# A change to a kernel

A Trainium2 kernel in Tile. Each change is traced through the code before it is run; then its result is given, and at the end why.

## The inputs

From the reference program:

~~~python
D_MODEL = 1024
BATCH = 1
SEQ = 512
DEPTH = 2
N_META = 16
CHUNK = 128
NORM_EPS = 1e-6
SSD_HEADS = 4
SSD_HEAD_DIM = 64
SSD_WIDTH = SSD_HEADS * SSD_HEAD_DIM
SSD_GROUPS = 2
SSD_STATE = 128
SSD_CONV = 4
SSD_CONV_CH = SSD_WIDTH + 2 * SSD_GROUPS * SSD_STATE
SSD_IN = SSD_WIDTH + SSD_CONV_CH + SSD_HEADS
RWKV_HEADS = 4
RWKV_HEAD_DIM = 64
RWKV_WIDTH = RWKV_HEADS * RWKV_HEAD_DIM
RWKV_DECAY_RANK = 64
RWKV_A_RANK = 64
RWKV_GATE_RANK = 128
RWKV_IN = 3 * RWKV_WIDTH + RWKV_DECAY_RANK + RWKV_A_RANK + RWKV_GATE_RANK
RWKV_GN_EPS = 64e-5
LRU_BLOCKS = 4
LRU_BLOCK_DIM = 64
LRU_WIDTH = LRU_BLOCKS * LRU_BLOCK_DIM
LRU_CONV = 4
LRU_C = 8.0
LRU_IN = 2 * LRU_WIDTH
RET_HEADS = 4
RET_QK_DIM = 32
RET_V_DIM = 64
RET_WIDTH = RET_HEADS * RET_V_DIM
RET_IN = 2 * RET_HEADS * RET_QK_DIM + 2 * RET_WIDTH
RET_GN_EPS = 1e-5
ROPE_BASE = 10000.0
MIX_IN = SSD_IN + RWKV_IN + LRU_IN + RET_IN
MIX_WIDTH = SSD_WIDTH + RWKV_WIDTH + LRU_WIDTH + RET_WIDTH
~~~

The reference program's inputs, by name, type and shape:

~~~text
x: float32 [1, 512, 1024]
meta_tokens: float32 [16, 1024]
pre_mix_norm: float32 [2, 1024]
post_mix_norm: float32 [2, 1024]
pre_ffn_norm: float32 [2, 1024]
post_ffn_norm: float32 [2, 1024]
w_in: float32 [2, 1024, 3332]
w_out: float32 [2, 1024, 1024]
ssd_conv_w: float32 [2, 4, 768]
ssd_conv_b: float32 [2, 768]
ssd_dt_bias: float32 [2, 4]
ssd_a_log: float32 [2, 4]
ssd_d: float32 [2, 4]
ssd_norm_w: float32 [2, 256]
rwkv_mu: float32 [2, 1024]
rwkv_w0: float32 [2, 256]
rwkv_w2: float32 [2, 64, 256]
rwkv_a0: float32 [2, 256]
rwkv_a2: float32 [2, 64, 256]
rwkv_g2: float32 [2, 128, 256]
rwkv_k_k: float32 [2, 256]
rwkv_k_a: float32 [2, 256]
rwkv_r_k: float32 [2, 4, 64]
rwkv_ln_w: float32 [2, 256]
rwkv_ln_b: float32 [2, 256]
lru_conv_w: float32 [2, 4, 256]
lru_conv_b: float32 [2, 256]
lru_wa: float32 [2, 4, 64, 64]
lru_ba: float32 [2, 256]
lru_wx: float32 [2, 4, 64, 64]
lru_bx: float32 [2, 256]
lru_lambda: float32 [2, 256]
ret_gn_w: float32 [2, 256]
ffn_w_gate: float32 [2, 1024, 2816]
ffn_w_up: float32 [2, 1024, 2816]
ffn_w_down: float32 [2, 2816, 1024]
~~~

## The kernel

This version passes the check below. Parts that the changes do not touch are left out, as marked.

~~~python
from collections import deque
from contextlib import ExitStack
import numpy as np
import concourse.bass as bass
import concourse.tile as tile
from concourse import mybir
from concourse._compat import with_exitstack
F32 = mybir.dt.float32
F32R = mybir.dt.float32r
I32 = mybir.dt.int32
AF = mybir.ActivationFunctionType
ALU = mybir.AluOpType
AX = mybir.AxisListType
PSUM = bass.MemoryType.PSUM
D = 1024
KD = 8
T = 528
NMETA = 16
DEPTH = 2
FT = 22
HALF = ((0, 264), (264, 264))
CHUNKS = ((0, 128), (128, 128), (256, 128), (384, 128), (512, 16))
NORM_EPS = 1e-6
RWKV_GN_EPS = 64e-5
RET_GN_EPS = 1e-5
UW = 540
_RW, _LR, _RE = 1028, 2052, 2564
IN_TILES = {
    "lat": _RW + 768, "k0": _RW + 256, "r0": _RW, "v0": _RW + 512,
    "k1": _RW + 384, "r1": _RW + 128, "v1": _RW + 640, "glat": _RW + 896,
    "rq": _RE, "rk": _RE + 128, "rv0": _RE + 256, "rv1": _RE + 384,
    "x0": 256, "x1": 384, "B0": 512, "B1": 640, "C0": 768, "C1": 896,
    "lx0": _LR, "lg0": _LR + 256, "lx1": _LR + 128, "lg1": _LR + 384,
    "rg0": _RE + 512, "rg1": _RE + 640, "z0": 0, "z1": 128,
}
IN_ORDER = list(IN_TILES)
NU_IN = len(IN_ORDER)
UNITS = NU_IN + 8 + 2 * FT + FT
Y_ORDER = ["rwkv0", "rwkv1", "lru0", "lru1", "ret0", "ret1", "ssd0", "ssd1"]
COLS = {}
NCOL = 0
for _n, _c in (
    ("pre_mix", 8), ("post_mix", 8), ("pre_ffn", 8), ("post_ffn", 8),
    ("sconv", 24), ("sconv_b", 6), ("s_d", 2), ("s_nw", 2),
    ("mu", 8), ("w0", 2), ("a0", 2), ("k_k", 2), ("k_a", 2), ("r_k", 2), ("ln_w", 2), ("ln_b", 2),
    ("lconv", 8), ("lconv_b", 2), ("ba", 2), ("bx", 2), ("lam", 2), ("gn_w", 2),
    ("dtb", 4), ("alog", 4),
):
    COLS[_n] = (NCOL, _c)
    NCOL += _c
def constants():
    p = np.arange(128)
    out = {}
    out["ident"] = np.eye(128)
    blk = (p[:, None] // 64 == p[None, :] // 64).astype(np.float64)
    out["blk64"] = blk
    out["cent"] = np.eye(128) - blk / 64
    s, t = p[:, None] % 64, p[None, :] % 64
    strict, incl = (s < t).astype(np.float64)[:, :64], (s <= t).astype(np.float64)[:, :64]
    out["gmask"] = np.concatenate([incl, strict, strict, incl], axis=1)
    c = np.arange(32)
    row = p % 64
    for b in (8, 16, 32):
        m = (row[:, None] // (2 * b) == c[None, :] // b) & (row[:, None] % (2 * b) >= b)
        out[f"lev{b}"] = m.astype(np.float64)
    out["bm8"] = (row[:, None] // 8 == np.arange(64)[None, :] // 8).astype(np.float64)
    out["id8"] = (row[:, None] % 8 == np.arange(8)[None, :]).astype(np.float64)
    out["tri"] = (p[:, None] <= p[None, :]).astype(np.float64)
    out["trirev"] = (p[:, None] > p[None, :]).astype(np.float64)
    out["negm"] = np.where(p[:, None] <= p[None, :], 0.0, -1e30)
    reset = np.ones((128, T))
    reset[:, ::64] = 0.0
    lg = np.log1p(-np.exp2(-5.0 - np.arange(4)))
    sc = 32.0 ** -0.5
    rel = p[None, :] - p[:, None]
    dec = np.where(rel[:, None, :] >= 0, np.exp(np.maximum(rel, 0)[:, None, :] * lg[None, :, None]), 0.0) * sc
    out["decT"] = dec.reshape(128, 512)
    hd = p // 32
    out["qdec"] = np.exp((p[None, :] + 1) * lg[hd][:, None])
    out["kdec"] = np.exp((127 - p)[:, None] * lg[hd][None, :]) * sc
    out["rblk"] = (hd[:, None] == (np.arange(256) // 64)[None, :]).astype(np.float64)
    out["hmask"] = (hd[:, None] == np.arange(4)[None, :]).astype(np.float64)
    out["gC"] = np.exp(128 * lg[hd])[:, None]
    half = 16
    freqs = (np.float32(10000.0) ** (-np.arange(half, dtype=np.float32) / np.float32(half))).astype(np.float32)
    ang = (np.arange(T, dtype=np.float32)[None, :] * freqs[p % 16][:, None]).astype(np.float32).astype(np.float64)
    rope = np.stack([np.cos(ang), np.sin(ang) * np.where(p % 32 < 16, -1.0, 1.0)[:, None], reset], axis=1)
    off, n = {}, 0
    for k, v in out.items():
        off[k] = (n, v.shape[1])
        n += v.shape[1]
    return np.concatenate([np.asarray(v, np.float32) for v in out.values()], axis=1), off, np.asarray(rope, np.float32)
CONST, COFF, ROPE = constants()
@with_exitstack
def trunk(ctx, tc, hT, wstream, wdt, cols, lora, lruw, const, rope, out, dbg=None):
    nc = tc.nc
    V, S, G, PE = nc.vector, nc.scalar, nc.gpsimd, nc.tensor
    dbg = dbg or {}
    cpool = ctx.enter_context(tc.tile_pool(name="cpool", bufs=1))
    wraw = ctx.enter_context(tc.tile_pool(name="wraw", bufs=3))
    whl = ctx.enter_context(tc.tile_pool(name="whl", bufs=3))
    ap = ctx.enter_context(tc.tile_pool(name="ap", bufs=16))
    up = ctx.enter_context(tc.tile_pool(name="up", bufs=NU_SLOTS))
    small = ctx.enter_context(tc.tile_pool(name="small", bufs=2))
    dram = ctx.enter_context(tc.tile_pool(name="dram", bufs=1, space=bass.MemoryType.DRAM))
    psb = ctx.enter_context(tc.tile_pool(name="psb", bufs=3, space=PSUM))
    psr = ctx.enter_context(tc.tile_pool(name="psr", bufs=3, space=PSUM))
    psm = ctx.enter_context(tc.tile_pool(name="psm", bufs=2, space=PSUM))
    ident = cpool.tile([128, 128], F32, name="ident")
    cst = cpool.tile([128, CONST.shape[1] - 128], F32, name="cst")
    def C(name, a=0, b=None):
        o, w = COFF[name]
        return cst[:, o - 128 + a : o - 128 + (w if b is None else b)]
    blk64 = C("blk64")
    id64 = cpool.tile([128, 64], F32, name="id64")
    ones = cpool.tile([128, 128], F32, name="ones")
    V.memset(ones, 1.0)
    eps_c = cpool.tile([128, 1], F32, name="eps_c")
    V.memset(eps_c, NORM_EPS)
    uid = [0]
    def nm(s):
        uid[0] += 1
        return f"{s}_{uid[0]}"
    def mx(shape=(128, 512)):
        return psm.tile(list(shape), F32, tag="mx", name=nm("mx"))
    def mxr(shape=(128, 512)):
        return psr.tile(list(shape), F32, tag="r", name=nm("mr"))
    def U(name, dt=F32, w=T):
        t = up.tile([128, UW], dt, tag="u", name=nm(name))
        return t[:, :w]
    def stt(eng, out, in0, scalar, in1, op0, op1):
        eng.scalar_tensor_tensor(out=out, in0=in0, scalar=scalar, in1=in1, op0=op0, op1=op1)
    def tt(eng, out, in0, in1, op):
        eng.tensor_tensor(out=out, in0=in0, in1=in1, op=op)
    def ts(eng, out, in0, s1, s2, op0, op1):
        eng.tensor_scalar(out=out, in0=in0, scalar1=s1, scalar2=s2, op0=op0, op1=op1)
    def mul(eng, out, a, b):
        tt(eng, out, a, b, ALU.mult)
    def add(eng, out, a, b):
        tt(eng, out, a, b, ALU.add)
    def sub(eng, out, a, b):
        tt(eng, out, a, b, ALU.subtract)
    def behind(after):
        stack = ExitStack()
        for a in after:
            stack.enter_context(tc.issue_after(a.ins))
        return stack
    last_hilo = []
    def hilo(hi, lo, src):
        last_hilo[:] = (S.copy(out=hi, in_=src), V.tensor_tensor(out=lo, in0=src, in1=hi.bitcast(F32), op=ALU.subtract))
    def rsqrt_small(v, n, m):
        r = small.tile([128, 32], F32, tag="rs_r", name=nm("rs_r"))[:n, :m]
        t = small.tile([128, 32], F32, tag="rs_t", name=nm("rs_t"))[:n, :m]
        hm = small.tile([128, 32], F32, tag="rs_h", name=nm("rs_h"))[:n, :m]
        ts(V, r.bitcast(I32), v.bitcast(I32), -0.5, float(0x5F3759DF), ALU.mult, ALU.add)
        V.tensor_scalar(out=hm, in0=v, scalar1=-0.5, scalar2=None, op0=ALU.mult)
        for _ in range(3):
            mul(V, t, r, r)
            mul(V, t, t, hm)
            stt(V, r, t, 1.5, r, ALU.add, ALU.mult)
        return r
    def softplus_small(x, n, m):
        tl = lambda s: small.tile([128, 32], F32, tag="sp_" + s, name=nm("sp"))[:n, :m]
        e, y, y2, p = tl("e"), tl("y"), tl("y2"), tl("p")
        S.activation(out=e, in_=x, func=AF.Abs)
        S.activation(out=e, in_=e, func=AF.Exp, scale=-1.0)
        V.tensor_scalar(out=y, in0=e, scalar1=2.0, scalar2=None, op0=ALU.add)
        V.reciprocal(out=y, in_=y)
        mul(V, y, y, e)
        mul(V, y2, y, y)
        V.tensor_scalar(out=p, in0=y2, scalar1=1.0 / 17, scalar2=None, op0=ALU.mult)
        for d in (15, 13, 11, 9, 7, 5, 3):
            stt(V, p, p, 1.0 / d, y2, ALU.add, ALU.mult)
        stt(V, p, p, 1.0, y, ALU.add, ALU.mult)
        V.tensor_scalar(out=y, in0=x, scalar1=0.0, scalar2=None, op0=ALU.max)
        o = small.tile([128, 32], F32, tag="sp_o", name=nm("sp_o"))[:n, :m]
        stt(V, o, p, 2.0, y, ALU.mult, ALU.add)
        return o
    class Stream:
        LA = 2
        def __init__(self):
            self.raw, self.q, self.extra = {}, deque(), {}
            self.nd = self.ns = self.ng = 0
        def dma(self):
            if self.nd < DEPTH * UNITS:
                r = wraw.tile([128, 1024], F32, tag="raw", name=nm("raw"))
                nc.sync.dma_start(out=r, in_=wstream[self.nd])
                self.raw[self.nd] = r
                self.nd += 1
        def split(self, after=()):
            with behind(after):
                self._split()
        def _split(self):
# ... lines 194 to 200 left out
            hi = pool.tile([128, 8, 128], F32R, tag="whi", name=nm("whi"), bufs=bufs)
            lo = pool.tile([128, 8, 128], F32R, tag="wlo", name=nm("wlo"), bufs=bufs)
# ... lines 203 to 206 left out
        def get(self):
            while self.ns <= self.ng + self.LA and self.ns < DEPTH * UNITS:
                self.split()
            self.ng += 1
            return self.q.popleft()
    W = Stream()
    def rstd_bc(accs, n, keep=None, prior=None):
        m = 88 if n % 88 == 0 else 128
        nch = n // m
        pc = mx()
        for c in range(nch):
            for i, acc in enumerate(accs):
                PE.matmul(pc[:m, c : c + 1], lhsT=acc[:, m * c : m * c + m], rhs=ones[:, 0:1], start=i == 0, stop=i == len(accs) - 1)
        if keep is None:
            rc = small.tile([128, 4], F32, tag="rc", name=nm("rc"))[:m, :nch]
        else:
            rc = keep[:m, 0, :nch]
        ms = pc[:m, :nch]
        if prior is not None:
            mul(V, rc, ms, prior[:m, 1, :nch])
            ms = rc
        S.activation(out=rc, in_=ms, func=AF.Sqrt, scale=1.0 / D, bias=eps_c[:m])
        V.reciprocal(out=rc, in_=rc)
        if prior is not None:
            mul(V, rc, rc, prior[:m, 0, :nch])
        if keep is not None:
            mul(V, keep[:m, 1, :nch], rc, rc)
        pr = mx()
        for c in range(nch):
            PE.matmul(pr[:, m * c : m * c + m], lhsT=rc[:, c : c + 1].to_broadcast([m, 128]), rhs=ident[:m, :m], start=True, stop=True)
        return pr[:, :n]
    class SumSq:
        def __init__(self, n):
            self.n, self.acc, self.cnt = n, None, 0
        def add(self, srcs):
            sq = pair_tile("sq", self.n)
            if isinstance(srcs, (list, tuple)):
                for a, src in enumerate(srcs):
                    S.activation(out=sq[:, a, :], in_=src, func=AF.Square)
            else:
                self.last = S.activation(out=sq, in_=srcs, func=AF.Square)
            self.merge(sq)
        def merge(self, sq):
            sq = sq.rearrange("p a b -> p (a b)")
            if self.cnt == 0:
                self.acc = sq
            else:
                add(V, self.acc, self.acc, sq)
            self.cnt += 1
        def rstd(self, **kw):
            w = self.acc.shape[1]
            return rstd_bc([self.acc[:, a : a + self.n] for a in range(0, w, self.n)], self.n, **kw)
    def pair(name, n, where=None):
        if where is up:
            t = up.tile([128, UW], F32R, tag="u", name=nm(name))
        else:
            t = (where or ap).tile([128, 528], F32R, tag="act", name=nm(name))
        t = t[:, 0 : 2 * n].rearrange("p (a b) -> p a b", a=2)
        return t[:, 0, :], t[:, 1, :]
    def split_half(name, src, n, pool=None):
        hi, lo = pair(name, n, pool)
        hilo(hi, lo, src)
        return hi, lo
    def norm_half(hs, n, wcol, ss, first=False):
        r = ss.rstd()
        res = []
        for k in range(KD):
            if k % 2 == 0:
                t = pair_tile("hnf", n)
            stt(V, t[:, k % 2, :], hs[k // 2][:, k % 2, :], wcol[:, k : k + 1], r, ALU.mult, ALU.mult)
            res.append(split_half("hn", t[:, k % 2, :], n))
            if first and k in (3, 7):
                W.split(tuple(last_hilo))
        return res
    def scaled_parts(t, n, wcol, k):
        hi, lo = pair("hn", n)
        S.activation(out=hi, in_=t, func=AF.Copy, scale=wcol[:, k : k + 1])
        stt(V, lo, t, wcol[:, k : k + 1], hi.bitcast(F32), ALU.mult, ALU.subtract)
        return hi, lo
    def pair_tile(name, n):
        return U(name, w=2 * n).rearrange("p (a b) -> p a b", a=2)
    def load_h(src, s, n, engines=(nc.sync,), tile=pair_tile):
        hs = [tile("h", n) for _ in range(KD // 2)]
        for k, t in enumerate(hs):
            engines[k % len(engines)].dma_start(out=t, in_=src[:, 2 * k : 2 * k + 2, s : s + n])
        return hs
    def big(ps, wt, acts, first, last):
        m = len(wt)
        for i, ((whi, wlo), (ahi, alo)) in enumerate(zip(wt, acts)):
            PE.matmul(ps, lhsT=whi, rhs=ahi, start=first and i == 0, stop=False)
            PE.matmul(ps, lhsT=whi, rhs=alo, start=False, stop=False)
            PE.matmul(ps, lhsT=wlo, rhs=ahi, start=False, stop=last and i == m - 1)
    def bank(n, i=0):
        return (psb.tile([128, 512], F32, tag="big", name=nm("pb")) if i == 0 else mxr())[:, :n]
    def product(w, acts, n, i=0):
        ps = bank(n, i)
        big(ps, [(w[0][:, k, :], w[1][:, k, :]) for k in range(KD)], acts, True, True)
        return ps
    colt = []
    def P(l, name, a=0, b=None):
        o, w = COLS[name]
        return colt[l][:, o + a : o + (w if b is None else b)]
    h_first = [load_h(hT, *HALF[0], engines=(nc.sync,))]
    for l in range(DEPTH):
        colt.append(cpool.tile([128, NCOL], F32, name=f"cols{l}"))
# ... lines 312 to 320 left out
    def first_norm(i):
        ss = SumSq(HALF[i][1])
        for t in h_first[i]:
            ss.add(t)
        if i == 0:
            W.split((ss.last,))
        hn[i] = norm_half(h_first[i], HALF[i][1], P(0, "pre_mix"), ss, i == 0)
    warm = cpool.tile([128, 1], F32, name="warm")
    S.activation(out=warm, in_=eps_c, func=AF.Sqrt)
# ... lines 330 to 333 left out
    with behind(first_hilo):
        lam_in = cpool.tile([128, 4], F32, name="lam_in")
        for l in range(DEPTH):
            V.tensor_scalar(out=lam_in[:, 2 * l : 2 * l + 2], in0=P(l, "lam"), scalar1=-1.0, scalar2=None, op0=ALU.mult)
        sp8 = cpool.tile([128, 4], F32, name="sp8")
        V.tensor_scalar(out=sp8, in0=softplus_small(lam_in, 128, 4), scalar1=8.0, scalar2=None, op0=ALU.mult)
        nsp8 = cpool.tile([128, 4], F32, name="nsp8")
        V.tensor_scalar(out=nsp8, in0=sp8, scalar1=-1.0, scalar2=None, op0=ALU.mult)
        der = []
        for l in range(DEPTH):
            d = {}
            def tl(name, w):
                return cpool.tile([128, w], F32, name=f"{name}{l}")
# ... lines 347 to 355 left out
    def tok_stats(y, n, var, c, tag):
        sq = small.tile([128, 256], F32, tag=tag, name=nm("gn_sq"), bufs=1)[:n]
        S.activation(out=sq, in_=y, func=AF.Square)
        V.tensor_reduce(out=var[:n, c, :], in_=sq.rearrange("p (h e) -> p h e", h=4), axis=AX.X, op=ALU.add)
    def gn_scale(var, eps):
        f = var.rearrange("p a b -> p (a b)")
        ts(V, f, f, 1.0 / 64, eps, ALU.mult, ALU.add)
        return rsqrt_small(f, 128, 20)
    def layer(l, halves, second, y_out):
        d = der[l]
        Pl = lambda name, a=0, b=None: P(l, name, a, b)
        lctx = ExitStack()
        cp = lctx.enter_context(tc.tile_pool(name=f"mix{l}", bufs=1))
        def finish(name, yf):
            k = Y_ORDER.index(name)
            for i, (s, n) in enumerate(halves):
                y_out[i][k] = split_half("y", yf[:, s : s + n], n)
        def proj_half(w, i, evac, b=0):
            s, n = HALF[i]
            evac(product(w, hn[i], n, b), s, n)
        def proj(evac):
            w = W.get()
            for i in range(2):
                proj_half(w, i, evac)
        def copy_to(dst, func=AF.Copy):
            return lambda ps, s, n: S.activation(out=dst[:, s : s + n], in_=ps, func=func)
        spilled, live = {}, {}
        def spill(name, func=AF.Copy):
            t = U("sp_" + name)
            proj(copy_to(t, func))
            dst = dram.tile([128, T], F32, name=nm("spill"))
            nc.sync.dma_start(out=dst, in_=t)
            spilled[name] = dst
        def keep(name, func=AF.Copy):
            live[name] = U(name)
            proj(copy_to(live[name], func))
        def fetch(name):
            if name in live:
                return live[name]
            t = U(name + "f")
            nc.sync.dma_start(out=t, in_=spilled[name])
            return t
        mu_idx = {"r0": 0, "r1": 1, "k0": 2, "k1": 3, "v0": 4, "v1": 5, "lat": 6, "glat": 7}
        rw = {}
        lora_t = cp.tile([128, 512], F32, tag="lora", name=nm("lora"))
        with behind(first_hilo):
            nc.scalar.dma_start(out=lora_t, in_=lora[l])
        edge = cp.tile([128, 8], F32, tag="edge", name=nm("edge"))
# ... lines 404 to 408 left out
            def f(ps, s, n):
                tmp = rw["tmp"]()[:, 0 : n + 1]
                S.activation(out=tmp[:, 1 : n + 1], in_=ps, func=AF.Copy, scale=mu)
                if s == 0:
                    V.memset(tmp[:, 0:1], 0.0)
                    S.copy(out=edge[:, i : i + 1], in_=tmp[:, n : n + 1])
                else:
                    S.copy(out=tmp[:, 0:1], in_=edge[:, i : i + 1])
                stt(V, dst[:, s : s + n], ps, omu, tmp[:, 0:n], ALU.mult, ALU.add)
            return f
        def rwkv_lat():
            S.activation(out=rw["lat"][0:64], in_=rw["lat"][0:64], func=AF.Tanh)
        def rwkv_reset(pp):
            rw["reset"] = pp.tile([128, T], F32, tag="reset", name=nm("reset"), bufs=1)
            nc.scalar.dma_start(out=rw["reset"], in_=rope[:, 2])
        def slots(t, j, i0, i1):
            for c, i in ((0, i0), (1, i1)):
                yield (t[:, j, 0:4, c, i, :],
                       lambda x, c=c: x[:, 0:512].rearrange("p (a b c) -> p a b c", a=4, b=2)[:, :, c, :],
                       lambda x, o, c=c: x[:, 0:520].rearrange("p (a b c) -> p a b c", a=4, b=2)[:, :, c, o : o + 64])
            yield t[:, j, 4, 0, i0, 0:16], lambda x: x[:, 512:528], lambda x, o: x[:, 520 + o : 536 + o]
        def rwkv_decays(pp, js):
            lat = rw["lat"]
            for j in js:
                rw[f"ld{j}"], rw[f"a{j}"] = (pp.tile([128, UW], F32, tag="pre", name=nm(x))[:, :T] for x in ("ld", "a"))
                for s, n in HALF:
                    for rows, dst, b in ((slice(0, 64), rw[f"ld{j}"], "w0"), (slice(64, 128), rw[f"a{j}"], "a0")):
                        ps = mxr()[:, :n]
                        PE.matmul(ps, lhsT=lora_t[rows, 128 * j : 128 * j + 128], rhs=lat[rows, s : s + n], start=True, stop=True)
                        S.activation(out=dst[:, s : s + n], in_=ps, func=AF.Sigmoid, bias=Pl(b, j, j + 1))
        def rwkv_pre(j, pp):
            Up = lambda name, w=T: pp.tile([128, UW], F32, tag="pre", name=nm(name))[:, :w]
# ... lines 441 to 450 left out
            nr = small.tile([128, 12], F32, tag="kk_n", name=nm("kk_n"))[:88]
# ... lines 452 to 484 left out
        def rwkv_bonus(j):
            r, k, v = rw[f"r{j}"], rw[f"k{j}"], rw[f"v{j}"]
            stt(V, r, r, Pl("r_k", j, j + 1), k, ALU.mult, ALU.mult)
            bv_t[j] = cp.tile([128, T], F32, tag="bv", name=nm("bv"), bufs=2)
            for s, n in HALF:
                ps = mxr()[:, :n]
                PE.matmul(ps, lhsT=blk64, rhs=r[:, s : s + n], start=True, stop=True)
                mul(V, bv_t[j][:, s : s + n], ps, v[:, s : s + n])
            S.activation(out=bv_t[j], in_=bv_t[j], func=AF.Identity, bias=Pl("ln_b", j, j + 1))
        def token_major(cp, tag, n=5):
            t = cp.tile([128, n, 256], F32, tag=tag, name=nm("yc"))
            return [t[:, c, :] for c in range(n)]
        def rwkv_core(rp):
            core = lambda name, shape, bufs=1: rp.tile(shape, F32, tag="rc_" + name, name=nm(name), bufs=bufs)
            AR, BK, PC = rw["AR"], rw["BK"], rw["PC"]
# ... lines 500 to 502 left out
            var = cp.tile([128, 5, 4], F32, tag="rc_var", name=nm("var"))
# ... lines 504 to 511 left out
            for p in range(5):
# ... lines 513 to 526 left out
                RZ = core("RZ", [128, 2, 4, 128])
                BT = core("BT", [128, 2, 4, 64])
# ... lines 529 to 531 left out
                GM = []
# ... lines 533 to 613 left out
                QT = core("QT", [128, 2, 2, 64])
                GT = core("GT", [128, 2, 2, 64])
# ... lines 616 to 666 left out
                m = small.tile([128, 4], F32, tag="gn_m", name=nm("gn_m"))[:nt]
# ... lines 668 to 693 left out
        def conv(name, wname, bname, i):
            xp = U(name + "p", w=T + 3)
            V.memset(xp[:, 0:3], 0.0)
            proj(lambda ps, s, n: S.copy(out=xp[:, 3 + s : 3 + s + n], in_=ps))
            t = U(name + "c")
            w = Pl(wname, 4 * i, 4 * i + 4)
            S.activation(out=t, in_=xp[:, 0:T], func=AF.Identity, scale=w[:, 0:1], bias=Pl(bname, i, i + 1))
            for q in range(1, 4):
                stt(V, t, xp[:, q : q + T], w[:, q : q + 1], t, ALU.mult, ALU.add)
            return t
        def ssd_conv(name, i):
            t = conv(name, "sconv", "sconv_b", i)
            S.activation(out=t, in_=t, func=AF.Silu)
            sd[name] = t
        def ssd_dt(cp):
            w4 = cp.tile([128, KD, 4], F32, tag="wdt", name=nm("wdt"))
            w8 = cp.tile([128, KD, 8], F32R, tag="wdt8", name=nm("wdt8"))
# ... lines 711 to 713 left out
            raw = U("dtraw")[0:8]
            for i, (s, n) in enumerate(HALF):
                ps = mx()[0:8, :n]
                for k in range(KD):
                    for q in range(2):
                        PE.matmul(ps, lhsT=w8[:, k, :], rhs=hn[i][k][q], start=k == 0 and q == 0, stop=k == KD - 1 and q == 1)
                V.tensor_copy(raw[:, s : s + n], ps)
            pt = mx()
            for c, (t0, n) in enumerate(CHUNKS):
                PE.transpose(pt[:n, 8 * c : 8 * c + 8], raw[:, t0 : t0 + n], ident[0:8, 0:8])
            tl = lambda name, k=5: cp.tile([128, k, 4], F32, tag=name, name=nm(name))
            dt, lo = tl("dt"), tl("dtlo")
            V.memset(dt[:, 4, :], 0.0)
            V.memset(lo[:, 4, :], 0.0)
            for t, o in ((dt, 0), (lo, 4)):
                V.tensor_copy(t[:, 0:4, :], pt[:, 0:32].rearrange("p (a b) -> p a b", b=8)[:, :, o : o + 4])
                V.tensor_copy(t[0:16, 4, :], pt[0:16, 32 + o : 36 + o])
            add(V, dt, dt, lo)
            add(V, dt, dt, Pl("dtb").unsqueeze(1).to_broadcast([128, 5, 4]))
            f = lambda x: x.rearrange("p a b -> p (a b)")
            V.tensor_copy(f(dt), softplus_small(f(dt), 128, 20))
            dta = tl("dta")
            mul(V, dta, dt, d["A"].unsqueeze(1).to_broadcast([128, 5, 4]))
            pa = mx()
            PE.matmul(pa[:, 0:16], lhsT=C("tri"), rhs=f(dta)[:, 0:16], start=True, stop=True)
            PE.matmul(pa[0:16, 16:20], lhsT=C("tri")[0:16, 0:16], rhs=f(dta)[0:16, 16:20], start=True, stop=True)
# ... lines 740 to 749 left out
        def ssd_core(cp):
            core = lambda name, shape, bufs=1: cp.tile(shape, F32, tag="sc_" + name, name=nm(name), bufs=bufs)
            h4 = lambda x: x.rearrange("p (h e) -> p h e", h=4)
            St = None
            yf = [cp.tile([128, T], F32, tag="syf", name=nm("syf"), bufs=2) for _ in range(2)]
            for c, (t0, n) in enumerate(CHUNKS):
                tk = slice(t0, t0 + n)
                tail = c == 4
                pt = mx()
                for i, name in enumerate(("x0", "x1") if tail else ("x0", "x1", "B0", "B1")):
                    PE.transpose(pt[:n, 128 * i : 128 * i + 128], sd[name][:, tk], ident)
                xdt = core("xdt", [128, 4, 64])
                tt(V, xdt[:n], h4(pt[:n, 0:256]), sd["dt"][:n, c, :].unsqueeze(2).to_broadcast([n, 4, 64]), ALU.mult)
                if not tail:
                    Bt = core("Bt", [128, 256])
                    S.copy(out=Bt, in_=pt[:, 256:512])
                    xdd = core("xdd", [128, 4, 64])
                    tt(G, xdd, xdt, sd["dec"][:, c, :].unsqueeze(2).to_broadcast([128, 4, 64]), ALU.mult)
                pb = mx()
                for h in range(4):
                    PE.matmul(pb[:, 128 * h : 128 * h + n], lhsT=sd["dta"][:n, c, h : h + 1].to_broadcast([n, 128]),
                              rhs=C("tri")[:n, :n], start=True, stop=True)
                pc = mx()
                for g in range(2):
                    PE.matmul(pc[:n, 128 * g : 128 * g + n], lhsT=sd[f"B{g}"][:, tk], rhs=sd[f"C{g}"][:, tk], start=True, stop=True)
                L = core("L", [128, 4, 128])
                for h in range(4):
                    stt(V, L[:n, h, :n], pb[:n, 128 * h : 128 * h + n], sd["acs"][:n, c, h : h + 1], C("negm")[:n, :n],
                        ALU.subtract, ALU.min)
                S.activation(out=L[:n, :, :n], in_=L[:n, :, :n], func=AF.Exp)
                for g in range(2):
                    tt(V, L[:n, 2 * g : 2 * g + 2, :n], L[:n, 2 * g : 2 * g + 2, :n],
                       pc[:n, 128 * g : 128 * g + n].unsqueeze(1).to_broadcast([n, 2, n]), ALU.mult)
                py = mx()
                for h in range(4):
                    PE.matmul(py[:n, 64 * h : 64 * h + 64], lhsT=L[:n, h, :n], rhs=xdt[:n, h, :], start=True, stop=True)
                ysb = core("ysb", [128, 256])
                if St is None:
                    S.copy(out=ysb[:n], in_=py[:n, 0:256])
                else:
                    for g in range(2):
                        PE.matmul(py[:n, 256 + 128 * g : 384 + 128 * g], lhsT=sd[f"C{g}"][:, tk], rhs=St[:, 2 * g : 2 * g + 2, :],
                                  start=True, stop=True)
                    tt(V, h4(ysb[:n]), h4(py[:n, 256:512]), sd["ea"][:n, c, :].unsqueeze(2).to_broadcast([n, 4, 64]), ALU.mult)
                    add(V, ysb[:n], ysb[:n], py[:n, 0:256])
                if not tail:
                    pS = mx()
                    for g in range(2):
                        PE.matmul(pS[:, 128 * g : 128 * g + 128], lhsT=Bt[:, 128 * g : 128 * g + 128],
                                  rhs=xdd[:, 2 * g : 2 * g + 2, :], start=True, stop=True)
                    Sn = core("S", [128, 4, 64], 2)
                    if St is None:
                        S.copy(out=Sn, in_=h4(pS[:, 0:256]))
                    else:
                        for h in range(4):
                            stt(V, Sn[:, h, :], St[:, h, :], sd["tot"][:, c, h : h + 1], pS[:, 64 * h : 64 * h + 64], ALU.mult, ALU.add)
                    St = Sn
                pt2 = mx()
                for j in range(2):
                    PE.transpose(pt2[:, 128 * j : 128 * j + n], ysb[:n, 128 * j : 128 * j + 128], ident[:n, :n])
                    stt(V, yf[j][:, tk], sd[f"x{j}"][:, tk], Pl("s_d", j, j + 1), pt2[:, 128 * j : 128 * j + n], ALU.mult, ALU.add)
            sd["yf"] = yf
        def ssd_final():
            yf = sd["yf"]
            for j in range(2):
                z = fetch(f"z{j}")
                mul(V, yf[j], yf[j], z)
                sq = UL("ssq")
                S.activation(out=sq, in_=yf[j], func=AF.Square)
                pc = mx()
                for q in range(6):
                    PE.matmul(pc[:88, q : q + 1], lhsT=sq[:, 88 * q : 88 * q + 88], rhs=ones[:, 0:1], start=True, stop=True)
                v = small.tile([128, 8], F32, tag="ss_v", name=nm("ss_v"))[:88, 0:6]
                ts(V, v, pc[:88, 0:6], 1.0 / 128, NORM_EPS, ALU.mult, ALU.add)
                r = rsqrt_small(v, 88, 6)
                for i, (s, n) in enumerate(HALF):
                    ps = mx()[:, :n]
                    for q in range(3):
                        e = 3 * i + q
                        PE.matmul(ps[:, 88 * q : 88 * q + 88], lhsT=r[:, e : e + 1].to_broadcast([88, 128]), rhs=ident[:88, :88],
                                  start=True, stop=True)
                    stt(V, yf[j][:, s : s + n], yf[j][:, s : s + n], Pl("s_nw", j, j + 1), ps, ALU.mult, ALU.mult)
                finish(f"ssd{j}", yf[j])
        lr = {}
        def lru_w(cp):
            lr["w"] = cp.tile([128, 4, 128], F32, tag="lruw", name=nm("lruw"))
            with behind(first_hilo):
                nc.scalar.dma_start(out=lr["w"], in_=lruw[l])
        def lru_x(j):
            lr[j] = conv(f"lx{j}", "lconv", "lconv_b", j)
        def lru_core(j):
            xc = lr[j]
            tr, ti = UL("ltr"), UL("lti")
            for s, n in HALF:
                for i, (dst, b) in enumerate(((tr, "ba"), (ti, "bx"))):
                    ps = mxr()[:, :n]
                    PE.matmul(ps, lhsT=lr["w"][:, 2 * i + j, :], rhs=xc[:, s : s + n], start=True, stop=True)
                    S.activation(out=dst[:, s : s + n], in_=ps, func=AF.Sigmoid, bias=Pl(b, j, j + 1))
            th, a2 = UL("lth"), UL("la2")
            S.activation(out=th, in_=tr, func=AF.Tanh, scale=d["sp8"][:, j : j + 1])
            S.activation(out=tr, in_=tr, func=AF.Exp, scale=d["nsp8"][:, j : j + 1])
            S.activation(out=a2, in_=tr, func=AF.Square)
            stt(V, a2, a2, 1.0, th, ALU.add, ALU.mult)
            S.activation(out=a2, in_=a2, func=AF.Sqrt)
            mul(V, ti, ti, xc)
            mul(V, ti, ti, a2)
            V.tensor_tensor_scan(out=xc, data0=tr, data1=ti, initial=0.0, op0=ALU.mult, op1=ALU.add)
        def lru_y(j):
            gb = fetch(f"lg{j}")
            mul(V, lr[j], lr[j], gb)
        re = {}
        def ret_tables():
            re["cos"], re["sin"] = U("cos"), U("sin")
            nc.scalar.dma_start(out=re["cos"], in_=rope[:, 0])
            nc.scalar.dma_start(out=re["sin"], in_=rope[:, 1])
        def ret_rope(name):
            sw = fetch(name)
            t, o = U(name + "c"), U(name)
            mul(V, t, sw, re["cos"])
            V.stream_shuffle(out=o, in_=sw, mask=[(i + 16) % 32 for i in range(32)])
            mul(V, o, o, re["sin"])
            add(V, o, o, t)
            re[name] = o
            return t
        def ret_q():
            qd = ret_rope("rq")
            mul(V, qd[:, 0:512].rearrange("p (a b) -> p a b", a=4), re["rq"][:, 0:512].rearrange("p (a b) -> p a b", a=4),
                C("qdec").unsqueeze(1).to_broadcast([128, 4, 128]))
            mul(V, qd[:, 512:528], re["rq"][:, 512:528], C("qdec", 0, 16))
            re["qd"] = qd
        def ret_core(cp):
            core = lambda name, shape, bufs=1: cp.tile(shape, F32, tag="re_" + name, name=nm(name), bufs=bufs)
            h4 = lambda x: x.rearrange("p (h e) -> p h e", h=4)
            var = core("var", [128, 5, 4], 1)
            V.memset(var, 1.0)
            yc = token_major(cp, "re_yc")
            v = [fetch("rv0"), fetch("rv1")]
            R = None
            for c, (t0, n) in enumerate(CHUNKS):
                tk = slice(t0, t0 + n)
                tail = c == 4
                pt = mx()
                for j in range(2):
                    PE.matmul(pt[:n, 128 * j : 128 * j + 128], lhsT=v[j][:, tk], rhs=C("cent"), start=True, stop=True)
                if not tail:
                    PE.transpose(pt[:n, 256:384], re["rk"][:, tk], ident)
                vt = core("vt", [128, 256])
                S.copy(out=vt[:n], in_=pt[:n, 0:256])
                qx = core("qx", [128, 4, 128])
                tt(V, qx[:, :, :n], re["rq"][:, tk].unsqueeze(1).to_broadcast([128, 4, n]),
                   C("hmask").unsqueeze(2).to_broadcast([128, 4, n]), ALU.mult)
                psc = mx().rearrange("p (h t) -> p h t", h=4)
                PE.matmul(psc[:n, :, :n], lhsT=re["rk"][:, tk], rhs=qx[:, :, :n], start=True, stop=True)
                sc = core("sc", [128, 4, 128])
                mul(V, sc[:n, :, :n], psc[:n, :, :n], C("decT").rearrange("p (h t) -> p h t", h=4)[:n, :, :n])
                py = mx()
                if R is not None:
                    PE.matmul(py[:n, 0:256], lhsT=re["qd"][:, tk], rhs=R, start=True, stop=False)
                for h in range(4):
                    PE.matmul(py[:n, 64 * h : 64 * h + 64], lhsT=sc[:n, h, :n], rhs=vt[:n, 64 * h : 64 * h + 64],
                              start=R is None, stop=R is None or h == 3)
                if not tail:
                    kd = core("kd", [128, 128])
                    mul(V, kd, pt[:, 256:384], C("kdec"))
                    pk = mx()
                    PE.matmul(pk[:, 0:256], lhsT=kd, rhs=vt, start=True, stop=True)
                    Rn = core("R", [128, 256], 2)
                    mul(V, Rn, pk[:, 0:256], C("rblk"))
                    if R is not None:
                        stt(V, Rn, R, C("gC"), Rn, ALU.mult, ALU.add)
                    R = Rn
                S.copy(out=yc[c][:n], in_=py[:n, 0:256])
                tok_stats(py[:n, 0:256], n, var, c, "re_sq")
            re["var"], re["yc"] = var, yc
        def ret_final():
            h4 = lambda x: x.rearrange("p (h e) -> p h e", h=4)
            yc = re["yc"]
            rs = gn_scale(re["var"], RET_GN_EPS)
            g = [fetch("rg0"), fetch("rg1")]
            for c, (t0, n) in enumerate(CHUNKS):
                mul(V, h4(yc[c][:n]), h4(yc[c][:n]), rs[:n, 4 * c : 4 * c + 4].unsqueeze(2).to_broadcast([n, 4, 64]))
                pt = mxr()
                for j in range(2):
                    PE.transpose(pt[:, 128 * j : 128 * j + n], yc[c][:n, 128 * j : 128 * j + 128], ident[:n, :n])
                    stt(V, g[j][:, t0 : t0 + n], pt[:, 128 * j : 128 * j + n], Pl("gn_w", j, j + 1),
                        g[j][:, t0 : t0 + n], ALU.mult, ALU.mult)
        names = IN_ORDER[:7]
        with tc.tile_pool(name=f"wxi{l}", bufs=4) as wx:
            for q in range(3, 7):
                W.extra[l * UNITS + q] = wx, 4
            ws = [W.get() for _ in names[:3]]
            evac = [rwkv_mix(n) for n in names]
            rw["tmp"] = lambda: wx.tile([128, HALF[0][1] + 1], F32, tag="mixed", name=nm("mixed"), bufs=2)
            for n in names:
                V.memset(rw[n][:, 0:1], 0.0)
            for q in range(2):
                proj_half(ws[q], 0, evac[q], q % 2)
            second()
            ws += [W.get() for _ in names[3:]]
            for q in range(2, 7):
                proj_half(ws[q], 0, evac[q], q % 2)
            for q, (w, f) in enumerate(zip(ws, evac)):
                proj_half(w, 1, f, q % 2)
                if q == 0:
                    rwkv_lat()
        with tc.tile_pool(name=f"rw{l}", bufs=1) as rp:
            rw["AR"] = rp.tile([128, 2, 5, 2, 3, 64], F32, tag="AR", name=nm("AR"))
            rw["BK"] = rp.tile([128, 2, 5, 2, 2, 64], F32, tag="BK", name=nm("BK"))
            rw["PC"] = rp.tile([128, 2, 8], F32, tag="PC", name=nm("PC"))
            with tc.tile_pool(name=f"pre{l}", bufs=10) as pp:
                rw["tmp"] = lambda: U("mixed")
                rwkv_reset(pp)
                rwkv_decays(pp, (0,))
                proj(rwkv_mix("glat"))
                S.activation(out=rw["glat"], in_=rw["glat"], func=AF.Sigmoid)
                rwkv_decays(pp, (1,))
                rwkv_pre(0, pp)
                rwkv_pre(1, pp)
                keep("rq")
                keep("rk")
            with tc.tile_pool(name=f"core{l}", bufs=1) as rc:
                rwkv_core(rc)
        late = lctx.enter_context(tc.tile_pool(name=f"late{l}", bufs=20))
        UL = lambda name: late.tile([128, T], F32, tag="late", name=nm(name))
# ... lines 974 to 977 left out
        ret_q()
        ret_rope("rk")
        ret_core(cp)
        for i, name in enumerate(("x0", "x1", "B0", "B1", "C0", "C1")):
            ssd_conv(name, i)
        ssd_dt(cp)
        ssd_core(cp)
        lru_w(cp)
        for j in range(2):
            lru_x(j)
# ... lines 988 to 1000 left out
    rb = [cpool.tile([128, HALF[0][1]], F32, name=f"rb{i}") for i in range(2)]
    rc2 = [cpool.tile([128, 2, 4], F32, name=f"rc{i}") for i in range(2)]
    def post_half(srcs, r, n, store, hs, wcol=None, sq=True):
        parts = []
        for q in range(KD // 2):
            mul(V, srcs[q], srcs[q], r.unsqueeze(1).to_broadcast([128, 2, n]))
            add(V, hs[q], hs[q], srcs[q])
            if wcol is not None:
                for a in range(2):
                    parts.append(scaled_parts(hs[q][:, a, :], n, wcol, 2 * q + a))
        ss = SumSq(n) if sq else None
        for q in range(KD // 2):
            store(q, hs[q])
            if sq:
                ss.add(hs[q])
        return ss, parts
    def run_layer(l, second, h_in):
        last = l == DEPTH - 1
        halves = ((16, 256), (272, 256)) if last else HALF
        base = l * UNITS
        y = [[None] * KD, [None] * KD]
        layer(l, halves, second, y)
        if "y" in dbg and l == dbg.get("layer", 0):
            for k in range(KD):
                for i, (s, n) in enumerate(halves):
                    nc.sync.dma_start(out=dbg["y"][:, k, s : s + n], in_=y[i][k][0].bitcast(F32))
        if dbg.get("stop"):
            return None, None
        h_new = dram.tile([128, KD, T], F32, name=nm("hdram"))
        hn2, ss2 = [None, None], [None, None]
        g = [[None, None] for _ in range(FT)]
        def gate_up(f, i, wg, wu, pool=up):
            n = halves[i][1]
            pg, pu = product(wg, hn2[i], n), product(wu, hn2[i], n, 1)
            if f == 0:
                S.copy(out=rb[i][:, :n], in_=ss2[i].rstd(keep=rc2[i]))
            gf = U("gf", w=n)
            mul(V, gf, pg, rb[i][:, :n])
            S.activation(out=gf, in_=gf, func=AF.Silu)
            mul(V, gf, gf, pu)
            g[f][i] = split_half("g", gf, n, pool)
        sqs = [None, None]
        def evac(ps, dst, m, i, wname, sums):
            if m % 2 == 0:
                sqs[i] = pair_tile("sq", halves[i][1])
            S.activation(out=sqs[i][:, m % 2, :], in_=ps, func=AF.Square)
            S.activation(out=dst[m // 2][:, m % 2, :], in_=ps, func=AF.Copy, scale=P(l, wname, m, m + 1))
            if m % 2:
                sums[i].merge(sqs[i])
        with ExitStack() as octx:
            wx = octx.enter_context(tc.tile_pool(name=f"wxo{l}", bufs=6))
# ... lines 1052 to 1055 left out
            with tc.tile_pool(name=f"op{l}", bufs=16) as op:
                op_pair = lambda name, n: op.tile([128, 528], F32, tag="o", name=nm(name))[:, : 2 * n].rearrange("p (a b) -> p a b", a=2)
                o = [[op_pair("o", n) for _ in range(KD // 2)] for s, n in halves]
                hs = [load_h(h_in, s, n, tile=op_pair) for s, n in halves]
                sums = [SumSq(n) for s, n in halves]
                def out_half(m, i, w):
                    n = halves[i][1]
                    ps = product(w, y[i], n, i)
                    evac(ps, o[i], m, i, "post_mix", sums)
                def chain(i):
                    s, n = halves[i]
                    store = lambda q, t: nc.sync.dma_start(out=h_new[:, 2 * q : 2 * q + 2, s : s + n], in_=t)
                    ss2[i], hn2[i] = post_half(o[i], sums[i].rstd(), n, store, hs[i], P(l, "pre_ffn"))
                w0 = W.get()
                out_half(0, 0, w0)
# ... lines 1071 to 1085 left out
        with tc.tile_pool(name=f"ff{l}", bufs=NU2_SLOTS) as ff:
# ... lines 1087 to 1094 left out
            h_out = None if last else dram.tile([128, KD, T], F32, name=nm("hdram"))
            pss = {}
            def down(u, w, i):
                n = halves[i][1]
                q = 8 * u
                while q < 8 * u + 8:
                    m, k = divmod(q, FT)
                    cnt = min(8 * u + 8 - q, FT - k)
                    if k == 0:
# ... lines 1104 to 1107 left out
                    if k + cnt == FT:
                        if m % 2 == 0:
                            od[i].append(ap.tile([128, 528], F32, tag="act", name=nm("od"))[:, : 2 * n].rearrange("p (a b) -> p a b", a=2))
                        evac(pss[m, i], od[i], m, i, "post_ffn", sums)
                    q += cnt
            def end(i):
                s, n = halves[i]
                hs = load_h(h_mid, s, n)
                if last:
                    store = lambda q, t: (nc.sync, nc.scalar)[q % 2].dma_start(out=out[:, 2 * q : 2 * q + 2, s - NMETA : s - NMETA + n], in_=t)
                else:
                    store = lambda q, t: nc.sync.dma_start(out=h_out[:, 2 * q : 2 * q + 2, s : s + n], in_=t)
                ss, _ = post_half(od[i], sums[i].rstd(prior=rc2[i]), n, store, hs, sq=not last)
                if not last:
                    hn[i] = norm_half(hs, n, P(l + 1, "pre_mix"), ss)
# ... lines 1123 to 1140 left out
NU_SLOTS = 16
NU2_SLOTS = 32
def layout(inp):
    f = {k: np.asarray(v) for k, v in inp.items()}
    L = DEPTH
    h = np.concatenate([f["meta_tokens"], f["x"][0]], axis=0)
    hT = np.ascontiguousarray(h.T.reshape(KD, 128, T).transpose(1, 0, 2))
    def tiles(w):
        K, M = w.shape
        return w.reshape(K // 128, 128, M // 128, 128).transpose(2, 1, 0, 3)
# ... lines 1151 to 1161 left out
        streams.append(np.concatenate([win, wo, gu, wd], axis=0))
# ... lines 1163 to 1165 left out
    def col(v):
        return v.reshape(-1, 128).T
# ... lines 1168 to 1183 left out
        cl.append(np.concatenate([part[n] for n in COLS], axis=1))
# ... lines 1185 to 1194 left out
_NAMES = ["hT", "wstream", "wdt", "cols", "lora", "lruw", "const", "rope"]
def kernel(**inputs):
# ... lines 1197 to 1200 left out
    for name, a in zip(_NAMES, layout(inputs)):
        a = np.ascontiguousarray(a)
        arrays[f"in_{name}_dram"] = a
        args.append(nc.dram_tensor(f"in_{name}_dram", a.shape, mybir.dt.from_np(a.dtype), kind="ExternalInput").ap())
    o = nc.dram_tensor("out_0_dram", (128, KD, T - NMETA), F32, kind="ExternalOutput").ap()
# ... lines 1206 to 1211 left out
~~~

## The check

Each version is built for the chip and then run in the instruction-level simulator with its race detector on. The run must end, and the outputs must be finite and agree with the reference within bounds. A version can fail by a data race, a semaphore race, a deadlock, NaN or inf, wrong values, a read of memory that it has not written, or a refusal by the build. The simulator fills memory that was never written with NaN and refuses most reads of bytes that still belong to an earlier tile. Tile gives a tile its slot at its first write; tiles of one tag take their slots in the order in which the code first writes them, while other ready work may be reordered; a deadlock over slots is found when the kernel is built. The race detector takes semaphore waits and drains, with what follows from them, as order. Queue order serves between TensorE's matmuls and transposes, except in the row-tile case below; on another engine it does not order a compute instruction's write after an earlier compute instruction's read, whatever the distance. It also counts as data races, when nothing orders them, two engines on one PSUM bank and 32-partition quadrant, reads included; two matmuls from different row tiles of one tiling mode into one bank and quadrant; and two Pool instructions in which different Q7 cores both read or both write the same 16 partitions, the cores being counted from each operand's start partition. A wait on an engine's compute instruction covers its earlier compute instructions. Most reads of SBUF or PSUM bytes last written under another tensor's name are refused, padding included.

## Change 1, to the kernel above

~~~diff
--- before.py
+++ after.py
@@ -79,7 +79,7 @@
     out["qdec"] = np.exp((p[None, :] + 1) * lg[hd][:, None])
     out["kdec"] = np.exp((127 - p)[:, None] * lg[hd][None, :]) * sc
     out["rblk"] = (hd[:, None] == (np.arange(256) // 64)[None, :]).astype(np.float64)
-    out["hmask"] = (hd[:, None] == np.arange(4)[None, :]).astype(np.float64)
+    out["hmask"] = (hd[:, None] % 2 == np.arange(2)[None, :]).astype(np.float64)
     out["gC"] = np.exp(128 * lg[hd])[:, None]
     half = 16
     freqs = (np.float32(10000.0) ** (-np.arange(half, dtype=np.float32) / np.float32(half))).astype(np.float32)
@@ -117,6 +117,8 @@
     V.memset(ones, 1.0)
     eps_c = cpool.tile([128, 1], F32, name="eps_c")
     V.memset(eps_c, NORM_EPS)
+    eps_r = cpool.tile([128, 1], F32, name="eps_r")
+    V.memset(eps_r, RET_GN_EPS)
     uid = [0]
     def nm(s):
         uid[0] += 1
@@ -880,9 +882,7 @@
         def ret_core(cp):
             core = lambda name, shape, bufs=1: cp.tile(shape, F32, tag="re_" + name, name=nm(name), bufs=bufs)
             h4 = lambda x: x.rearrange("p (h e) -> p h e", h=4)
-            var = core("var", [128, 5, 4], 1)
-            V.memset(var, 1.0)
-            yc = token_major(cp, "re_yc")
+            yr = core("yr", [128, 2, T])
             v = [fetch("rv0"), fetch("rv1")]
             R = None
             for c, (t0, n) in enumerate(CHUNKS):
@@ -895,19 +895,26 @@
                     PE.transpose(pt[:n, 256:384], re["rk"][:, tk], ident)
                 vt = core("vt", [128, 256])
                 S.copy(out=vt[:n], in_=pt[:n, 0:256])
-                qx = core("qx", [128, 4, 128])
-                tt(V, qx[:, :, :n], re["rq"][:, tk].unsqueeze(1).to_broadcast([128, 4, n]),
-                   C("hmask").unsqueeze(2).to_broadcast([128, 4, n]), ALU.mult)
-                psc = mx().rearrange("p (h t) -> p h t", h=4)
-                PE.matmul(psc[:n, :, :n], lhsT=re["rk"][:, tk], rhs=qx[:, :, :n], start=True, stop=True)
+                qx = core("qx", [128, 2, 128])
+                tt(V, qx[:, :, :n], re["rq"][:, tk].unsqueeze(1).to_broadcast([128, 2, n]),
+                   C("hmask").unsqueeze(2).to_broadcast([128, 2, n]), ALU.mult)
+                psc = [mx()[:, 0:256].rearrange("p (h t) -> p h t", h=2) for _ in range(2)]
+                for i in range(2):
+                    rows = slice(64 * i, 64 * i + 64)
+                    PE.matmul(psc[i][:n, :, :n], lhsT=re["rk"][rows, tk], rhs=qx[rows, :, :n], start=True, stop=True)
                 sc = core("sc", [128, 4, 128])
-                mul(V, sc[:n, :, :n], psc[:n, :, :n], C("decT").rearrange("p (h t) -> p h t", h=4)[:n, :, :n])
+                for i in range(2):
+                    hs = slice(2 * i, 2 * i + 2)
+                    mul(V, sc[:n, hs, :n], psc[i][:n, :, :n], C("decT").rearrange("p (h t) -> p h t", h=4)[:n, hs, :n])
                 py = mx()
                 if R is not None:
-                    PE.matmul(py[:n, 0:256], lhsT=re["qd"][:, tk], rhs=R, start=True, stop=False)
+                    for j in range(2):
+                        PE.matmul(py[:, 128 * j : 128 * j + n], lhsT=R[:, 128 * j : 128 * j + 128], rhs=re["qd"][:, tk],
+                                  start=j == 0, stop=False, skip_group_check=True)
                 for h in range(4):
-                    PE.matmul(py[:n, 64 * h : 64 * h + 64], lhsT=sc[:n, h, :n], rhs=vt[:n, 64 * h : 64 * h + 64],
-                              start=R is None, stop=R is None or h == 3)
+                    j, hh = divmod(h, 2)
+                    PE.matmul(py[64 * hh : 64 * hh + 64, 128 * j : 128 * j + n], lhsT=vt[:n, 64 * h : 64 * h + 64], rhs=sc[:n, h, :n],
+                              start=R is None and j == 0, stop=True, skip_group_check=True)
                 if not tail:
                     kd = core("kd", [128, 128])
                     mul(V, kd, pt[:, 256:384], C("kdec"))
@@ -918,21 +925,21 @@
                     if R is not None:
                         stt(V, Rn, R, C("gC"), Rn, ALU.mult, ALU.add)
                     R = Rn
-                S.copy(out=yc[c][:n], in_=py[:n, 0:256])
-                tok_stats(py[:n, 0:256], n, var, c, "re_sq")
-            re["var"], re["yc"] = var, yc
+                S.copy(out=yr[:, :, tk], in_=py[:, 0:256].rearrange("p (j t) -> p j t", j=2)[:, :, :n])
+            re["yr"] = yr
         def ret_final():
-            h4 = lambda x: x.rearrange("p (h e) -> p h e", h=4)
-            yc = re["yc"]
-            rs = gn_scale(re["var"], RET_GN_EPS)
+            yr = re["yr"]
             g = [fetch("rg0"), fetch("rg1")]
-            for c, (t0, n) in enumerate(CHUNKS):
-                mul(V, h4(yc[c][:n]), h4(yc[c][:n]), rs[:n, 4 * c : 4 * c + 4].unsqueeze(2).to_broadcast([n, 4, 64]))
-                pt = mxr()
-                for j in range(2):
-                    PE.transpose(pt[:, 128 * j : 128 * j + n], yc[c][:n, 128 * j : 128 * j + 128], ident[:n, :n])
-                    stt(V, g[j][:, t0 : t0 + n], pt[:, 128 * j : 128 * j + n], Pl("gn_w", j, j + 1),
-                        g[j][:, t0 : t0 + n], ALU.mult, ALU.mult)
+            for j in range(2):
+                sq = UL("rsq")
+                S.activation(out=sq, in_=yr[:, j, :], func=AF.Square)
+                for s, n in HALF:
+                    ps = mxr()[:, :n]
+                    PE.matmul(ps, lhsT=blk64, rhs=sq[:, s : s + n], start=True, stop=True)
+                    S.activation(out=sq[:, s : s + n], in_=ps, func=AF.Sqrt, scale=1.0 / 64, bias=eps_r)
+                V.reciprocal(out=sq, in_=sq)
+                stt(V, g[j], yr[:, j, :], Pl("gn_w", j, j + 1), g[j], ALU.mult, ALU.mult)
+                mul(V, g[j], g[j], sq)
         names = IN_ORDER[:7]
         with tc.tile_pool(name=f"wxi{l}", bufs=4) as wx:
             for q in range(3, 7):
~~~

### Trace

1. The hunks, in order.
- `hmask` shrinks from 4 columns to 2; `CONST`, `COFF` and the width of `cst` follow.
- `eps_r`, a [128,1] cpool tile, is memset to `RET_GN_EPS`.
- In `ret_core`, `var`, its memset and `yc` go; `yr` [128,2,528] (tag `re_yr`, bufs 1) comes.
- `qx` becomes [128,2,128]; `psc` becomes two `mx()` tiles, fed by K=64 matmuls on rows 0-63 and 64-127; `sc` is filled by two `mul`s.
- `py` is transposed: channels on partitions, tokens on columns 128j..128j+n, with new start flags.
- One `S.copy` moves `py` to `yr`; `tok_stats` goes.
- `ret_final` takes sums of squares by `blk64`, then Sqrt, reciprocal and two products, with an `UL("rsq")` tile per j.

2. Mask. `hd = p // 32`, so `hd % 2 == i` gives column 0 to heads 0 and 2, and column 1 to heads 1 and 3. Rows 0-63 of `qx[:, 0]` keep head 0 and of `qx[:, 1]` head 1; rows 64-127 keep heads 2 and 3. So `psc[0]` holds heads 0,1 and `psc[1]` heads 2,3. They go to `sc[:n, hs, :n]` with `hs` = 0:2 and 2:4, against the same `hs` of `decT`. The heads match. After `hmask` only `gC` moves, by two columns, and `C` reads `COFF`. The printed code names `hmask` only here; the DMA filling `cst` is left out.

3. Operand legality of `psc`. `lhsT=re["rk"][rows, tk]` and `rhs=qx[rows, :, :n]` both start at partition 0 or 64. Output is 2n = 256 columns, inside one bank. The lora matmuls use the same row halves. In the tail, n = 16: output is `[:16, :, :16]`, and `mul` reads exactly that.

4. Do the two row tiles meet in one PSUM bank? Each `psc[i]` is its own `mx()` tile. Live tiles do not share a bank. Should `psc[1]` later receive the bank of `psc[0]`, that happens after release, which follows the V `mul` reading `psc[0]`; PE then waits on V and V on the first matmul. That is an order by semaphores, not by queue. The Trainium skill's PSUM page warns of row tiles in one bank and quadrant; neither case produces it.

5. Does a slot cycle arise, with `psm` at bufs=2? For chunk 0: `pt` takes one slot, `psc[0]` the other, and the first write of `psc[1]` finds none free. `pt` lives until `mul(V, kd, pt[:, 256:384], ...)`, further down; `psc[0]` lives until its `mul`, which is also later in code than the second matmul. The question is whether either reader depends on `psc[1]`.
- The `mul` for i=0 needs the first matmul, `decT` and the `sc` slot. `sc` has one slot; its previous holder is released after the preceding chunk's four `py` matmuls, none of which need this chunk.
- The `kd` product needs `pt` and the `kd` slot, whose last reader is the preceding `pk` matmul, and nothing of `psc[1]`.

Both are ready work and may go ahead of the blocked matmul. `psc[1]` then takes a freed slot, and its own `mul` frees it. `py` comes next, then `pk` once `pt` or another tile is released. Middle chunk c=2 has the same shape; `R` has two slots. In the tail there is no `kd`: `pt` ends with the `vt` copy. `qx` of chunk c+1 waits for the second `psc` matmul of chunk c, an earlier instruction. No cycle closes.

6. `py` accumulation, chunk 0 (`R is None`). h=0: partitions 0-63, columns 0-127, start=True; it clears the bank's bits in quadrants 0,1. h=1: partitions 64-127, start=True; it clears quadrants 2,3 only, so h=0 is untouched. h=2 and h=3 (j=1) have start=False on columns 128-255, whose bits those clears left unset, so they overwrite. Clear works per bank and quadrant, set per quadrant and output column, as the skill's PSUM page has it. All 256 columns on 128 partitions are written.

7. `py`, chunk 1 on. The j=0 matmul with start=True covers 128 partitions and clears all four quadrants; j=1 overwrites on clear bits. Each h matmul then finds its bits set and adds. Tail: columns 0-15 and 128-143 get both terms, and the copy's `[:, :, :n]` reads only those. These matmuls all contract from row 0, so their differing placement is by column, which PE may do in one bank. `skip_group_check=True` is a builder argument whose other uses are not printed.

8. Values of `py`. `lhsT=vt[:n, 64h:64h+64]`, `rhs=sc[:n, h, :n]` gives [e, t] = sum over s of v[s,e]·sc[s,t], the transpose of the old product. `R[:, 128j:...]` as lhsT with `qd` as rhs is the transpose of the old cross term. Head h = 2j+hh lands at partition 64hh of block j, that is channel 128j+64hh+e, the layout of `g[j]`.

9. `yr`. The copy writes `yr[:, :, tk]`; the five chunks cover 0..527 under that name before `ret_final` reads. ScalarE reads PSUM fp32 and writes SBUF, legal. Its 4224 bytes replace 5120 for `yc` plus `var`, so no space sum is needed. `rwkv_core` names its own `var`, and `token_major`, `tok_stats` and `gn_scale` remain defined.

10. `ret_final`. `vt` is centred per head by `cent`, so `y` has zero mean over 64 channels and the mean square is the variance, as before. `blk64` sums squares within each 64-partition half and repeats the sum there; Sqrt(x/64 + 1e-5) then reciprocal equals the old scale. Sqrt error of tens of ULP on this engine is small.

11. Overwrite hazard: `S.activation(out=sq[:, s:s+n], in_=ps, ...)` writes what the matmul read. It reads `ps`, so it follows that matmul's completion. The second half is disjoint. The reciprocal follows both, by tile dependences. `ps` is 264 columns in one `psr` bank.

12. `bias=eps_r` is [128,1] on 128 partitions, memset at the start. `UL` is defined when `late` opens, before `ret_core` is even called; the call site of `ret_final` is left out, as is whatever consumes `g` (it stays reachable through `live["rg0"]` and `live["rg1"]`, unchanged objects). `late` has 20 slots; printed users are eight for lru, two `ssq`, two `rsq`. No exhaustion follows from that.

13. Engine neighbours: the second `stt` and `mul` both write `g[j]` on V, with ordinary tracked dependences. `yr` and `g[j]` start at partition 0, so no quadrant difference arises. Nothing was added on Pool.

14. Weighing. No fault was followed to a failure. The riskiest access is the first write of `psc[1]` with two `psm` slots; it closes on `mul(V, sc[:n, hs, :n], psc[i][:n, :, :n], ...)`, whose i=0 trip needs only `psc[0]`. The start flags of `py` come next, closed by `start=R is None and j == 0`. Remaining doubt lies with the builder's argument and left-out callers. The forecast is a pass.

Verdict before the run: it passes the check (chance of passing: 82 in 100).

### Result

The version passed the check. It also gave the right result on a Trainium2 chip.

## Why change 1 passed

A near version failed with a data race:

~~~text
PsumBankConflict: PSUM bank conflict (core 0): PE WRITE(mx_372_2312) and the earlier PE WRITE(mx_372_2312) both use PSUM bank 7, partitions 0-31, and nothing orders them: the earlier instruction is PE instruction #721 and engine PE is only synchronized with PE instructions through #704. PSUM collision: two Tensor Engine matmuls from different row tiles (stationary operands at SBUF partitions 0 and 64, tiling mode 32x128) write the same PSUM bank quadrant (partitions 0-127 and 0-127) without ordering. The PE array runs different row tiles of one tiling mode concurrently; on trn2 this is NRT error 1004 (PSUM_COLLISION) at 4 or more fp32 columns per matmul and silently wrong sums at 1-2 columns [cut]
~~~

From that version to this one:

~~~diff
--- before.py
+++ after.py
@@ -80,5 +80,5 @@
     out["kdec"] = np.exp((127 - p)[:, None] * lg[hd][None, :]) * sc
     out["rblk"] = (hd[:, None] == (np.arange(256) // 64)[None, :]).astype(np.float64)
-    out["hmask"] = (hd[:, None] == np.arange(4)[None, :]).astype(np.float64)
+    out["hmask"] = (hd[:, None] % 2 == np.arange(2)[None, :]).astype(np.float64)
     out["gC"] = np.exp(128 * lg[hd])[:, None]
     half = 16
@@ -896,11 +896,15 @@
                 vt = core("vt", [128, 256])
                 S.copy(out=vt[:n], in_=pt[:n, 0:256])
-                psc = [mx().rearrange("p (h t) -> p h t", h=4) for _ in range(2)]
-                for h in range(4):
-                    rows = slice(32 * h, 32 * h + 32)
-                    PE.matmul(psc[h % 2][:n, h // 2, :n], lhsT=re["rk"][rows, tk], rhs=re["rq"][rows, tk], start=True, stop=True)
+                qx = core("qx", [128, 2, 128])
+                tt(V, qx[:, :, :n], re["rq"][:, tk].unsqueeze(1).to_broadcast([128, 2, n]),
+                   C("hmask").unsqueeze(2).to_broadcast([128, 2, n]), ALU.mult)
+                psc = [mx()[:, 0:256].rearrange("p (h t) -> p h t", h=2) for _ in range(2)]
+                for i in range(2):
+                    rows = slice(64 * i, 64 * i + 64)
+                    PE.matmul(psc[i][:n, :, :n], lhsT=re["rk"][rows, tk], rhs=qx[rows, :, :n], start=True, stop=True)
                 sc = core("sc", [128, 4, 128])
                 for i in range(2):
-                    mul(V, sc[:n, i::2, :n], psc[i][:n, 0:2, :n], C("decT").rearrange("p (h t) -> p h t", h=4)[:n, i::2, :n])
+                    hs = slice(2 * i, 2 * i + 2)
+                    mul(V, sc[:n, hs, :n], psc[i][:n, :, :n], C("decT").rearrange("p (h t) -> p h t", h=4)[:n, hs, :n])
                 py = mx()
                 if R is not None:
~~~

The easiest place to break is the score product, now split into matmuls on 64-row halves. `PE.matmul(psc[i][:n, :, :n], lhsT=re["rk"][rows, tk], rhs=qx[rows, :, :n], ...)` gives each half, starting at partition 0 or 64, its own `mx()` tile. The skill's PSUM page says that different row tiles may not access one bank at once and that software must order them. Two live tiles never share a bank. If `psc[1]` takes over the bank of `psc[0]`, it does so after the release that follows the Vector `mul` reading `psc[0]`.

The near version wrote `psc[h % 2][:n, h // 2, :n]` with 32-row slices, so heads 0 and 2, at partitions 0 and 64, shared one tile. Its message names those partitions, "tiling mode 32x128" and one tile, `mx_372_2312`, in bank 7. Which chunk that was is not printed. TensorE order does not cover two different row tiles of one tiling mode that write the same bank and quadrant.

The two-column `hmask` lets one matmul per half produce both of its heads, so no tile receives two row tiles. `hs = slice(2 * i, 2 * i + 2)` puts the pairs back in head order.

The trace in hindsight. Step 4 decided it, asking whether the two row tiles meet in one bank; step 5 closed the slot question with two `psm` slots.

The recount agrees: `yr` takes 4224 bytes against 5120 for `yc`; the printed `UL` users are 8, 2 and 2, or 12 of 20 slots; the `psc` output is 256 columns.

Step 12 rests partly on left-out lines, the call of `ret_final` and the use of `g`; step 7 left `skip_group_check=True` unjudged. The pass settles both for this build, and the right result on the chip supports the `py` flag reasoning of steps 6 and 7.

To carry over. When a contraction is split over row slices of the array, list for each PSUM tile the start partitions of the operands and of the output of every matmul written to it; two different row tiles of one tiling mode that write the same bank and quadrant need separate tiles or an order between them.
